# A change to a kernel

A Trainium2 kernel in raw Bass. Each change is traced through the code before it is run; then its result is given, and at the end why.

## The inputs

From the reference program:

~~~python
D_MODEL = 1024
BATCH = 1
SEQ = 512
DEPTH = 1
HEAD_DIM = 64
DIL_GROUPS = ((128, 1), (512, 4), (2048, 16))
N_DIL_GROUPS = 3
A_HEADS_PER_GROUP = 4
A_HEADS = N_DIL_GROUPS * A_HEADS_PER_GROUP
A_WIDTH = A_HEADS * HEAD_DIM
A_OUT = A_HEADS_PER_GROUP * HEAD_DIM
SB_HEADS = 8
SB_WIDTH = SB_HEADS * HEAD_DIM
BLOCK = 128
ROPE_THETA = 10000.0
MEM_LEN = 256
X_HEADS = 4
X_HEAD_DIM = 128
X_WIDTH = X_HEADS * X_HEAD_DIM
D_FF = ((8 * D_MODEL // 3 + 127) // 128) * 128
CONV_WIDTH = 3
EPS = 1e-6
IN_COLS = 3 * A_WIDTH + 3 * SB_WIDTH + 2 * D_MODEL
DEPTH_2 = 2
CHUNK = 64
N_MIXERS = 2
N_A_LAYERS = (DEPTH_2 + 1) // 2
N_B_LAYERS = DEPTH_2 // 2
N_VRES = max(N_B_LAYERS - 1, 0)
PLE_DIM = 256
D_FF_2 = 2816
RMS_EPS = 1e-6
GMLP_BLOCK = 128
GMLP_WIDTH = 2 * D_MODEL
GMLP_GROUPS = 8
GMLP_GROUP_DIM = GMLP_WIDTH // GMLP_GROUPS
LN_EPS = 1e-5
RWKV_HEAD_DIM = 64
RWKV_HEADS = D_MODEL // RWKV_HEAD_DIM
DECAY_LORA = 64
AAA_LORA = 64
MV_LORA = 32
GATE_LORA = 160
GN_EPS = 64e-5
def setup_inputs(seed=0):
    out = dict(first_inputs(seed))
    for name, value in second_inputs(seed + 1).items():
        if name != "x":
            out[name + "_2"] = value
    return out
def setup_inputs(seed=0):
    import zlib
    import numpy as np
    out = dict(_drawn_inputs(seed))
    spreads = {}
    factors = {'ln_mix_g': 3.902,
     'b_gate': 8.0,
     'ln_x_g': 8.0,
     'ln_mem_g': 8.0,
     'conv_b': 18.885,
     'a_b_in_2': 2.805,
     'b_a0_2': 2.688,
     'b_k_k_2': 64.0,
     'ln_ffn_g': 8.0}
    for name, (base, spread) in spreads.items():
        noise = np.random.default_rng([zlib.crc32(name.encode()), seed]).standard_normal(out[name].shape)
        drawn = base * np.exp(spread * noise) if base else spread * noise
        out[name] = __import__('jax').numpy.asarray(drawn.astype(out[name].dtype))
    for name, factor in factors.items():
        out[name] = (out[name] * factor).astype(out[name].dtype)
    return out
~~~

## The kernel

This version passes the check below. Parts that the changes do not touch are left out, as marked.

~~~python
from contextlib import ExitStack
import numpy as np
import concourse.bass as bass
from concourse import mybir
P = 128
T = 512
TB = T // P
D = 1024
KD = D // P
MEM = 256
FF = 2816
KF = FF // P
HALF = KF // 2
SLOT = 2048
HD = 64
# ... lines 16 to 23 left out
EPS, LN_EPS, GN_EPS = 1e-6, 1e-5, 64e-5
# ... lines 25 to 45 left out
VEC = {}
# ... lines 47 to 91 left out
class Steps:
    def __init__(self, sem, total=0):
        self.sem, self.total = sem, total
        self.base = self.per = 0
    def stage(self, per, units):
        self.base, self.per = self.total, per
        self.total += per * units
    def after(self, unit, step):
        return unit * self.per + (self.base + step)
    def before(self, unit, lag, step):
        return unit * self.per + (self.base + step - lag * self.per)
class Named(Steps):
    def __init__(self, sem, names, units, lead=False):
        Steps.__init__(self, sem, len(names) if lead else 0)
        self.names = names
        self.stage(len(names), units)
        self.next = 0
    def one(self, name):
        assert self.names[self.next % self.per] == name, (name, self.names[self.next % self.per])
        self.next += 1
        return 1
    def done(self, unit, name):
        return self.after(unit, self.names.index(name) + 1)
    def before_done(self, unit, name):
        return self.before(unit, 1, self.names.index(name) + 1)
# ... lines 117 to 120 left out
def _build(nc, io, ctx, stop):
# ... lines 122 to 138 left out
    xh = place("xh", [P, KD, T], F32R)
    xl = place("xl", [P, KD, T], F32R)
    vec = place("vec", [P, NVEC])
    const = place("const", [P, NCONST])
    rs = place("rs", [P, T])
    stats = place("stats", [P, 12])
    tmp = place("tmp", [P, 4, T])
# ... lines 146 to 148 left out
    KB = 1024
# ... lines 150 to 155 left out
    ps = ctx.enter_context(nc.psum_tensor("ps", [P, 8, T], F32))
    def table(name):
        return const[:, CONST[name]:CONST[name] + P]
    def col(name, n, count=1):
        return vec[:, VEC[name] + n:VEC[name] + n + count]
    def sem(name):
        return ctx.enter_context(nc.semaphore(name))
# ... lines 163 to 180 left out
    def load(sp, name, k, slot):
        source = io[name][k] if isinstance(k, int) else io[name][bass.ds(k, 1)].rearrange("a p w -> p (a w)")
# ... lines 183 to 199 left out
    def linear(name, kt, cols, xs, act_part=None, dve_part=None, steps=(0, 0), halves=False, token_major=0,
               last_rows=P, norms=None, sums=False):
# ... lines 202 to 218 left out
        with nc.Block(f"linear_{name}", no_gpsimd_drain=True) as block:
            @block.sync
            def _(sp):
                def body(i, u):
                    sp.wait_ge(lo_ready, i + (a + u + 1))
                    load(sp, name, i + (u + 2), (a + u) % 2)
                inside = max(count - 2, 0) // 2 * 2
                paired_loop(sp, inside, body)
                for n in range(a + inside, a + count):
                    if n + 2 < len(order):
                        sp.wait_ge(lo_ready, n + 1)
                        load(sp, *order[n + 2], n % 2)
# ... lines 231 to 258 left out
            def _(act):
                if norms:
                    norms.act(act)
                engine_loop(act, "hi", act_part)
            @block.vector
            def _(dve):
                if norms:
                    norms.dve(dve)
                if sums:
                    nc.vector.memset(rs[:, :], 0.0).then_inc(cleared.sem, 1)
                    dve.wait_ge(cleared.sem, cleared.after(0, 1))
                engine_loop(dve, "lo", dve_part)
            @block.tensor
            def _(pe):
                def multiply(u, half, m, t, fresh):
                    slot = (a + u * per + half) % 2
                    b, o = bank(u, m)
                    hi, lo = xs(t + half * kt)
# ... lines 277 to 322 left out
    x_split = lambda t: (xh[:, t, :], xl[:, t, :])
    class Pass:
        def __init__(self, number, source, gain, split=None, plain=None, onto=False, n_tok=T):
            self.source, self.gain, self.split, self.plain, self.onto, self.n_tok = source, gain, split, plain, onto, n_tok
            self.sums = ps[:, 7 - 5 * number, 0:n_tok // P]
            self.scale = ps[:, 6 - 3 * number, 0:n_tok]
            self.mean, self.root, self.inverse = (stats[:, 4 * n:4 * n + n_tok // P] for n in range(3))
            self.by = "tensor" if number else "before" if summed[0] else "vector"
            summed[0] = False
            self.at = {}
            for s, n in ((n_square, 0 if self.by == "before" else KD), (n_add, KD - 1 if self.by == "vector" else 0),
                         (n_sum, KD if self.by == "tensor" else 1), (n_mean, 1), (n_root, 1), (n_scale, 2), (n_spread, 1),
                         (n_value, KD), (n_onto, KD if onto else 0), (n_high, KD if split else 0),
                         (n_low, KD if split else 0)):
                self.at[s] = s.total
                s.total += n
# ... lines 339 to 374 left out
        def dve(self, dve):
# ... lines 376 to 393 left out
            for t in range(KD):
# ... lines 395 to 399 left out
                else:
                    value = self.scratch(2 + t % 2) if self.split else self.plain[:, t, :]
# ... lines 402 to 407 left out
        def add(self, dve, t):
            self.wait(dve, n_value, t + 1)
            nc.vector.scalar_tensor_tensor(h[:, t, :], self.scratch(2 + t % 2), vec[:, self.gain + t:self.gain + t + 1],
                                           h[:, t, :], ALU.mult, ALU.add).then_inc(n_onto.sem, 1)
        def low(self, dve, t):
            self.wait(dve, n_high, t + 1)
            hi, lo = self.split(t)
            nc.vector.tensor_tensor(lo, self.scratch(2 + t % 2), hi.bitcast(F32), ALU.subtract).then_inc(n_low.sem, 1)
    class Norms:
        def __init__(self, *passes):
            wanted = [dict(source=y, gain=g, onto=True) for y, g in pending] + list(passes)
            del pending[:]
            self.passes = [Pass(n, **p) for n, p in enumerate(wanted)]
        def act(self, act):
            for n, p in enumerate(self.passes):
                p.act(act, self.passes[n - 1] if n else None)
        def pe(self, pe):
            for p in self.passes:
                p.pe(pe)
        def dve(self, dve):
            for p in self.passes:
                p.dve(dve)
        def wait_tile(self, pe, t):
            self.passes[-1].wait_result(pe, t)
        def run(self, name):
            with nc.Block(f"norm_{name}", no_gpsimd_drain=True) as block:
                @block.scalar
                def _(act):
                    self.act(act)
                @block.tensor
                def _(pe):
                    self.pe(pe)
                @block.vector
                def _(dve):
                    self.dve(dve)
    summed = [False]
    pending = []
# ... lines 445 to 462 stand in the diff
            @block.sync
            def _(sp):
                for dst, src in pairs:
                    sp.dma_start(dst, src).then_inc(loaded, 16)
                sp.wait_ge(loaded, loads[0])
    def to_tiles(buf, blocks, scale=None):
        def part(dve, k, products, u):
            for m in range(blocks):
                dst = tile(buf, k * blocks + m)
                last = (nc.vector.tensor_copy(dst, products[m]) if scale is None else
                        nc.vector.tensor_scalar(dst, products[m], scale, None, ALU.mult))
            last.then_inc(psum_read.sem, 1)
        return part
    def onto_h(blocks):
        def part(dve, k, products, u):
            for m in range(blocks):
                dst = tile(h, k * blocks + m)
                last = nc.vector.tensor_tensor(dst, products[m], dst, ALU.add)
            last.then_inc(psum_read.sem, 1)
        return part
    def summing(move, buf, blocks):
        lag = 2 if blocks <= 2 else 1
        def dve_part(dve, k, products, u):
            move(dve, k, products, u)
            for m in range(blocks):
                dve.wait_ge(act_steps.sem, act_steps.after(k, m + 1))
                dve.wait_ge(dve_steps.sem, dve_steps.after(k, m))
                nc.vector.tensor_tensor(rs[:, :], rs[:, :], tmp[:, (u % lag * blocks + m) % 4, :],
                                        ALU.add).then_inc(dve_steps.sem, 1)
        def act_part(act, k, products, u):
            act.wait_ge(psum_read.sem, psum_read.after(k, 1))
            for m in range(blocks):
                act.wait_ge(dve_steps.sem, dve_steps.after(k, m - 3) if m >= 4 else dve_steps.before(k, lag, blocks))
                nc.scalar.activation(tmp[:, (u % lag * blocks + m) % 4, :], tile(buf, k * blocks + m),
                                     ACT.Square).then_inc(act_steps.sem, 1)
        return dict(dve_part=dve_part, act_part=act_part, steps=(blocks, blocks), sums=True)
    def to_tokens(buf, blocks):
        def part(act, k, products, u):
            src = ps[:, 4 * u:4 * u + (blocks + 1) // 2, :].rearrange("p b (t c) -> p (b t) c", c=256)
            dst = buf[:, :, k * 256:(k + 1) * 256] if isinstance(k, int) else buf[:, :, bass.ds(k * 256, 256)]
            nc.scalar.copy(dst, src).then_inc(psum_read.sem, 1)
# ... lines 504 to 507 left out
        def _(sp):
            load(sp, *order[0], 0)
            load(sp, *order[1], 1)
            sp.dma_start(h[:, :, :], io["x"]).then_inc(loaded, 16)
            sp.dma_start(vec[:, :], io["vec"]).then_inc(loaded, 16)
            sp.dma_start(const[:, :], io["const"]).then_inc(loaded, 16)
            sp.wait_ge(loaded, loads[0])
        @block.tensor
        def _(pe):
            pe.sem_inc(chunks_used, 2)
        @block.vector
        def _(dve):
            dve.sem_inc(psum_read.sem, 2)
            dve.sem_inc(dve_steps.sem, 8)
            dve.wait_ge(loaded, loads[0])
            halves = vec[:, VEC["norm"]:VEC["norm"] + 16 * KD].rearrange("p (a n) -> p a n", n=4 * KD)[:, :, KD:2 * KD]
            nc.vector.tensor_scalar(halves, halves, 0.5, None, ALU.mult)
            split_lo(dve, 0, 0, SLOT)
        @block.scalar
        def _(act):
            act.sem_inc(act_steps.sem, 8)
            split_hi(act, 0, 16, 0, SLOT)
    def done(name):
        if stop == name and pending:
            Norms().run("stop")
        return stop == name
# ... lines 534 to 541 left out
    def rotate(first_tile):
        def part(dve, k, products, u):
            one, two = products
# ... lines 545 to 560 left out
    SCALE = HD ** -0.5
# ... lines 562 to 582 left out
    with nc.Block("dilated_attention", no_gpsimd_drain=True) as block:
# ... lines 584 to 626 left out
        def _(dve):
# ... lines 628 to 653 left out
            def low(u):
                j, b = units[u]
                rows, cols = slice(HD * (j % 2), HD * (j % 2) + HD), slice(b * P, (b + 1) * P)
                dve.wait_ge(da_high.sem, da_high.after(u, 1))
                nc.vector.tensor_tensor(ya_l[rows, j // 2, cols], ps[rows, 7, 0:P], ya_h[rows, j // 2, cols].bitcast(F32),
                                        ALU.subtract).then_inc(da_low.sem, 1)
# ... lines 660 to 666 left out
        def _(act):
            def exps(u):
                n = offsets(units[u][1])[3]
                act.wait_ge(da_max.sem, da_max.after(u, 2))
                nc.scalar.activation(masked[:, u % 2, 0:n], masked[:, u % 2, 0:n], ACT.Exp, bias=stat[:, u % 2, 1:2],
                                     scale=SCALE, accum_out=stat[:, u % 2, 2:3]).then_inc(da_exp.sem, 1)
# ... lines 673 to 709 left out
    with nc.Block("stick_breaking", no_gpsimd_drain=True) as block:
# ... lines 711 to 722 left out
            def after(hd):
                pe.wait_ge(sb_cut.sem, sb_cut.after(hd, 4))
                if hd:
                    pe.wait_ge(sb_arg.sem, sb_arg.after(hd - 1, 3))
                for c in range(TB):
                    b, o = BANK[c]
                    for c2 in range(c, TB):
                        n = T - c2 * P
                        last = nc.tensor.matmul(ps[:, 3 + b, o + (c2 - c) * P:o + (c2 - c) * P + n],
                                                table("later" if c2 == c else "ones"), soft[:, SB[c2]:SB[c2] + n],
                                                start=(c2 == c), stop=(c2 == TB - 1), skip_group_check=True)
                last.then_inc(sb_after.sem, 1)
# ... lines 735 to 774 left out
        def _(dve):
            for hd in range(SBH):
# ... lines 777 to 780 left out
                nc.vector.scalar_tensor_tensor(soft[:, :], z[:, :], 0.0, keep[:, :], ALU.max,
                                               ALU.add).then_inc(sb_keep.sem, 1)
# ... lines 783 to 786 left out
                nc.vector.scalar_tensor_tensor(stick[:, :], z[:, :], 0.0, keep[:, :], ALU.min,
                                               ALU.subtract).then_inc(sb_self.sem, 1)
                dve.wait_ge(sb_self.sem, sb_self.after(hd, 1))
                dve.wait_ge(sb_after.sem, sb_after.after(hd, 1))
                for b, o, n in LINES:
                    nc.vector.tensor_tensor(stick[:, o:o + n], stick[:, o:o + n], ps[:, 3 + b, 0:n],
                                            ALU.subtract).then_inc(sb_arg.sem, 1)
                dve.wait_ge(sb_arg.sem, sb_arg.after(hd, 3))
                for c in range(TB):
                    nc.vector.tensor_tensor(stick[:, SB[c]:SB[c] + P], stick[:, SB[c]:SB[c] + P], table("causal"),
                                            ALU.add).then_inc(sb_arg.sem, 1)
                dve.wait_ge(sb_high.sem, sb_high.after(hd, 1))
                nc.vector.tensor_tensor(yb_l[lane(hd), hd // 2, :], ps[lane(hd), 6 + hd % 2, :],
                                        yb_h[lane(hd), hd // 2, :].bitcast(F32), ALU.subtract).then_inc(sb_low.sem, 1)
# ... lines 801 to 803 left out
    mix = area("mix", [P, KD, T], 64 * KB)
    def gate(act, k, products, u):
        for m in range(2):
            last = nc.scalar.activation(tile(gates, k * 2 + m), products[m], ACT.Sigmoid, bias=vcol("b_gate", k * 2 + m))
        last.then_inc(psum_read.sem, 1)
    def gated_a(dve, k, products, u):
        for m in range(KD):
            last = nc.vector.tensor_tensor(mix[:, m, :], products[m], gates[:, m, :], ALU.mult)
        last.then_inc(psum_read.sem, 1)
    def gated_b(dve, k, products, u):
        for m in range(4):
            last = nc.vector.tensor_tensor(tmp[:, m, :], products[m], gates[:, KD + 4 * k + m, :], ALU.mult)
        last.then_inc(psum_read.sem, 1)
        dve.wait_ge(psum_read.sem, psum_read.after(k, 1))
        for m in range(4):
            last = nc.vector.tensor_tensor(mix[:, 4 * k + m, :], mix[:, 4 * k + m, :], tmp[:, m, :], ALU.add)
        last.then_inc(dve_steps.sem, 1)
        dve.wait_ge(dve_steps.sem, dve_steps.after(k, 1))
# ... lines 822 to 829 stand in the diff
    mem_h, mem_l = area("mem_h", [P, KD, MEM], 8 * KB, F32R), area("mem_l", [P, KD, MEM], 16 * KB, F32R)
    xk, xv = area("xk", [P, XH, MEM], 24 * KB), area("xv", [P, 2, XH * P], 28 * KB)
    xq = area("xq", [P, XH, T], 32 * KB)
    xo_h, xo_l = area("xo_h", [P, XH, T], 40 * KB, F32R), area("xo_l", [P, XH, T], 48 * KB, F32R)
# ... lines 834 to 838 left out
    linear("xk", KD, 256, mem_split, dve_part=to_tiles(xk, 2),
           norms=split_norm(VEC["ln_mem"], mem, mem_split, n_tok=MEM))
    linear("xv", KD, 256, mem_split, act_part=to_tokens(xv, 2), token_major=2)
    linear("xq", KD, 256, x_split, dve_part=to_tiles(xq, 2), norms=split_norm(VEC["ln_x"]))
    XSCALE = P ** -0.5
# ... lines 844 to 847 left out
    with nc.Block("cross_attention", no_gpsimd_drain=True) as block:
# ... lines 849 to 899 left out
        def _(act):
            def exps(u):
# ... lines 902 to 904 left out
                nc.scalar.activation(xe[:, u % 2, :], ps[:, u % 2, 0:MEM], ACT.Exp, bias=stat[:, u % 2, 1:2],
                                     scale=XSCALE, accum_out=stat[:, u % 2, 2:3]).then_inc(da_exp.sem, 1)
# ... lines 907 to 932 left out
    def swiglu_dve(dve, k, products, u):
        dve.wait_ge(act_steps.sem, act_steps.after(k, 1))
        dve.wait_ge(dve_steps.sem, dve_steps.before(k, 2, 2))
        nc.vector.tensor_tensor(tmp[:, 2 + u, :], products[1], tmp[:, u, :], ALU.mult).then_inc(dve_steps.sem, 1)
# ... lines 937 to 941 left out
    def conv_dve(dve, k, products, u):
# ... lines 943 to 946 left out
        for side in range(2):
            nc.vector.tensor_scalar(conv[:, side, :], products[side], tap(side, 2), vcol("conv_b", k + side * KF),
                                    ALU.mult, ALU.add).then_inc(dve_steps.sem, 1)
        for back in (1, 2):
            for side in range(2):
                dve.wait_ge(dve_steps.sem, dve_steps.after(k, 2 * back - 1 + side))
                nc.vector.scalar_tensor_tensor(conv[:, side, back:T], products[side][:, 0:T - back], tap(side, 2 - back),
                                               conv[:, side, back:T], ALU.mult, ALU.add).then_inc(dve_steps.sem, 1)
        dve.wait_ge(dve_steps.sem, dve_steps.after(k, 6))
        dve.wait_ge(act_steps.sem, act_steps.after(k, 1))
        nc.vector.tensor_tensor(tmp[:, 2 + u, :], conv[:, 1, :], tmp[:, u, :], ALU.mult).then_inc(dve_steps.sem, 1)
# ... lines 958 to 960 left out
    def conv_act(act, k, products, u):
        act.wait_ge(dve_steps.sem, dve_steps.after(k, 5))
        nc.scalar.activation(tmp[:, u, :], conv[:, 0, :], ACT.Silu).then_inc(act_steps.sem, 1)
        hidden_act(act, k, u, 7)
    linear("up_c", KD, 256, x_split, act_part=conv_act, dve_part=conv_dve, steps=(2, 8),
           norms=split_norm(VEC["ln_ffn"]))
    linear("down_c", HALF, P, hid_split, halves=True, **summing(onto_h(1), h, 1))
    def gain(layer, n):
        return VEC["norm"] + (layer * 8 + n) * KD
    def feed_forward(layer, n, before=()):
        linear(f"up_{layer}{n}", KD, 256, x_split, act_part=swiglu_act, dve_part=swiglu_dve, steps=(2, 2),
               norms=split_norm(gain(layer, 4 * n), before=before))
        linear(f"down_{layer}{n}", HALF, P, hid_split, halves=True, **summing(to_tiles(ybuf, 1), ybuf, 1))
        pending.append((ybuf, gain(layer, 4 * n + 1)))
    pt = area("pt", [P, 2, T], 16 * KB)
    pt_h, pt_l = area("pt_h", [P, 2, T], 20 * KB, F32R), area("pt_l", [P, 2, T], 24 * KB, F32R)
# ... lines 977 to 983 stand in the diff
            last.then_inc(psum_read.sem, 1)
        def proj_part(dve, k, products, u):
            for m in range(KD):
# ... lines 987 to 993 stand in the diff
        v = area("v", [P, TB, GW], 0)
        rows_b, rows_g = area("rows_b", [P, GW], 32 * KB), area("rows_g", [P, GW], 40 * KB)
        s = area("s", [P, KG, T], 48 * KB)
# ... lines 997 to 1002 left out
        def v_dve(dve, k, products, u):
# ... lines 1004 to 1006 left out
            nc.vector.tensor_tensor(tmp[:, 2 * u:2 * u + 2, :].rearrange("p b (t c) -> p (b t) c", c=256), src,
                                    bias.unsqueeze(1).broadcast_to([P, TB, 256]), ALU.add).then_inc(psum_read.sem, 1)
# ... lines 1009 to 1013 left out
        linear("gv", KD, 256, x_split, act_part=v_act, dve_part=v_dve, steps=(1, 0), token_major=TB,
               norms=split_norm(gain(0, 2)))
# ... lines 1016 to 1020 left out
        with nc.Block("gmlp_mix", no_gpsimd_drain=True) as block:
            @block.vector
            def _(dve):
                nc.vector.memset(ws[64:P, :, 0:64], 0.0).then_inc(g_mask.sem, 1)
                for b in range(TB):
                    nc.vector.tensor_reduce(vs[:, b, 0:1], v[:, b, :], AX.X, ALU.add).then_inc(g_mean.sem, 1)
# ... lines 1027 to 1029 left out
                    nc.vector.tensor_scalar(v[:, b, :], v[:, b, :], vs[:, b, 1:2], None,
                                            ALU.subtract).then_inc(g_mean.sem, 1)
                for b in range(TB):
                    dve.wait_ge(g_sq.sem, g_sq.after(b, 1))
                    nc.vector.tensor_scalar(vs[:, b, 3:4], vs[:, b, 2:3], 1.0 / GW, LN_EPS, ALU.mult,
                                            ALU.add).then_inc(g_scale.sem, 1)
                    dve.wait_ge(g_root.sem, g_root.after(b, 1))
                    nc.vector.reciprocal(vs[:, b, 5:6], vs[:, b, 4:5]).then_inc(g_scale.sem, 1)
# ... lines 1038 to 1047 left out
            def _(act):
                for b in range(TB):
                    act.wait_ge(g_mean.sem, g_mean.after(b, 3))
                    if b:
                        act.wait_ge(g_sq.sem, g_sq.after(b - 1, 1))
                    nc.scalar.activation(tmp[:, :, :].rearrange("p a t -> p (a t)"), v[:, b, :], ACT.Square,
                                         accum_out=vs[:, b, 2:3]).then_inc(g_sq.sem, 1)
                for b in range(TB):
                    act.wait_ge(g_scale.sem, g_scale.after(b, 1))
                    nc.scalar.activation(vs[:, b, 4:5], vs[:, b, 3:4], ACT.Sqrt).then_inc(g_root.sem, 1)
            @block.tensor
            def _(pe):
                pe.wait_ge(g_mask.sem, g_mask.after(0, 1))
                pe.wait_ge(g_done.sem, g_done.after(TB - 1, 2))
                for m in range(KG):
                    if m >= 8:
                        pe.wait_ge(g_bias.sem, g_bias.after(m - 8, 1))
                    for b in range(TB):
                        last = nc.tensor.matmul(ps[:, m % 8, b * P:(b + 1) * P], v[:, b, m * P:(m + 1) * P],
                                                ws[:, m // 2, :], start=True, stop=True, skip_group_check=True)
                    last.then_inc(g_mix.sem, 1)
# ... lines 1069 to 1091 left out
    feed_forward(0, 0, before=[dict(source=h, gain=VEC["ln_f"], plain=h)])
# ... lines 1093 to 1102 left out
    def rwkv():
        hn, dx = area("hn", [P, KD, T], 0), area("dx", [P, KD, T], 16 * KB)
        sg, ag = area("sg", [P, KD, T], 0), area("ag", [P, KD, T], 16 * KB)
        r, k, v = (area(name, [P, KD, T], at_ * KB) for name, at_ in (("r", 32), ("k", 48), ("v", 64)))
        lora = area("lora", [P, 4, T], 64 * KB)
        lh, ll = area("lh", [P, 4, T], 80 * KB, F32R), area("ll", [P, 4, T], 72 * KB, F32R)
        gl_h, gl_l = area("gl_h", [P, 2, T], 84 * KB, F32R), area("gl_l", [P, 2, T], 88 * KB, F32R)
        Norms(dict(source=h, gain=gain(1, 2), plain=hn)).run("rwkv")
        x_ready, x_high, x_used = roles("mixed_ready", "mixed_high", "mixed_used")
        with nc.Block("time_shift", no_gpsimd_drain=True) as block:
            @block.vector
            def _(dve):
# ... lines 1115 to 1143 stand in the diff
                    last = nc.scalar.activation(lora[0:n, first_tile + m, :], products[m][0:n], func)
                    last.then_inc(act_steps.sem, 1)
                act.wait_ge(act_steps.sem, act_steps.after(unit, len(rows)))
                act.sem_inc(psum_read.sem, 1)
                for m, n in enumerate(rows):
                    dst = lh[0:n, first_tile + m, :] if len(rows) == 1 else gl_h[0:n, m, :]
                    last = nc.scalar.copy(dst, lora[0:n, first_tile + m, :])
                last.then_inc(act_steps.sem, 1)
            def dve_part(dve, unit, products, u):
                dve.wait_ge(act_steps.sem, act_steps.after(unit, len(rows) + 1))
                for m, n in enumerate(rows):
                    hi = lh[0:n, first_tile + m, :] if len(rows) == 1 else gl_h[0:n, m, :]
# ... lines 1156 to 1172 stand in the diff
                    last = nc.scalar.activation(buf[:, m, :], products[m], ACT.Sigmoid, bias=col(bias, m))
                last.then_inc(psum_read.sem, 1)
# ... lines 1175 to 1181 stand in the diff
        x_area = place("x_area", [P, 16, T], offset=x_at)
        other = 1 - first["lora_g2"] % 2
        spare_h = place("spare_h", [P, 4, T], offset=wh_at + other * SLOT * 4)
        spare_l = place("spare_l", [P, 4, T], offset=wl_at + other * SLOT * 4)
        scratch = [x[:, n, :] for x, count in ((x_area, 16), (tmp, 4), (spare_h, 4), (spare_l, 4)) for n in range(count)]
        (e_kk, e_norm, e_sum, e_w, e_wi, e_wx, e_k2, e_rkr, t_a, t_b, t_k, t_r, t_v, ab_t, ab, rb_t, ak_t, rk_t, a_tok,
         b_tok, k_tok, v_tok, x_, xt_, z_, lv_, akv, u0, a_new) = scratch + [rs[:, :]]
# ... lines 1189 to 1191 left out
        ev = Named(sem("operands_vector"), ["kk", "sum", "before", "kscale", "k2", "rkr", "bonus", "cap", "inverse_norm",
                                            "unit_kk", "a", "ka", "b", "k", "r", "r_kept"], KD, lead=True)
        ea = Named(sem("operands_scalar"), ["square", "w", "wi", "wx", "v", "root", "wc"], KD, lead=True)
        et = Named(sem("operands_tensor"), ["norms", "bonuses"], KD, lead=True)
        vs = Named(sem("pair_vector"), ["ab_t", "ab", "x0", "x1", "xt0", "xt1", "lv1", "lv2", "ak_t", "add1", "addt1",
                                        "lv3", "rk_t", "add2", "addt2", "lv4", "add3", "addt3", "lv5", "add4", "addt4",
                                        "rb_t", "add5", "r_new", "m", "n"], KD, lead=True)
        as_ = Named(sem("pair_scalar"), ["b_tok", "a_tok", "z1", "k_tok", "v_tok", "z2", "z3", "akv", "z4", "z5", "u0",
                                         "a_new", "y0"], KD, lead=True)
        tp = Named(sem("pair_tensor"), ["ab_t", "ab", "b_tok", "a_tok", "z1", "ak_t", "rk_t", "dx1", "dxt1", "k_tok", "v_tok",
# ... lines 1202 to 1231 left out
        with nc.Block("rwkv_pairs", no_gpsimd_drain=True) as block:
            @block.vector
            def _(dve):
# ... lines 1235 to 1246 left out
                    mark(nc.vector.tensor_tensor(e_wx, e_sum, tile(sg, m), ALU.subtract), ev, "before")
# ... lines 1248 to 1276 left out
                def pair(m, more):
# ... lines 1278 to 1287 left out
                    def add(n):
# ... lines 1289 to 1395 left out
                    nc.tensor.matmul(ps[:, bank[name], :], table("heads"), x, start=True,
                                     stop=True).then_inc(et.sem, et.one(name))
# ... lines 1398 to 1504 left out
        with nc.Block("rwkv_chain", no_gpsimd_drain=True) as block:
            @block.vector
            def _(dve):
                nc.vector.tensor_copy(state[:, :, :], ag[:, :, 0:C]).then_inc(c_state.sem, 1)
                for c in range(1, NC):
                    at_ = slice(c * C, (c + 1) * C)
                    dve.wait_ge(c_m.sem, c_m.after(c - 1, 1))
                    if c + 1 < NC:
                        nc.vector.tensor_tensor(state[:, :, :], ps[:, 2 + c % 2, :].rearrange("p (m i) -> p m i", m=KD),
                                                wc[:, :, c:c + 1].broadcast_to([P, KD, C]), ALU.mult).then_inc(c_part.sem, 1)
                        dve.wait_ge(c_part.sem, c_part.after(c - 1, 1))
                        nc.vector.tensor_tensor(state[:, :, :], state[:, :, :], ag[:, :, at_],
                                                ALU.add).then_inc(c_state.sem, 1)
                    nc.vector.tensor_tensor(k[:, :, at_], ps[:, c % 2, :].rearrange("p (m t) -> p m t", m=KD), k[:, :, at_],
                                            ALU.add).then_inc(c_read.sem, 1)
            @block.tensor
            def _(pe):
                for c in range(1, NC):
# ... lines 1523 to 1526 left out
                    for m in range(KD):
                        for e in range(2):
                            rows = slice(HD * e, HD * e + HD)
                            nc.tensor.matmul(ps[rows, 2 + c % 2, m * C:(m + 1) * C], sg[rows, m, at_], state[rows, m, :],
                                             start=True, stop=True, skip_group_check=True)
                    for m in range(KD):
                        for e in range(2):
                            rows = slice(HD * e, HD * e + HD)
                            last = nc.tensor.matmul(ps[rows, c % 2, m * C:(m + 1) * C], state[rows, m, :], r[rows, m, at_],
                                                    start=True, stop=True, skip_group_check=True)
                    last.then_inc(c_m.sem, 1)
        c_part.total -= 2
        c_state.total -= 1
        c_y.total -= NC
# ... lines 1541 to 1590 stand in the diff
    if done("rwkv"):
        return finish_with(ctx, nc, io, h[:, :, :], stored)
    feed_forward(1, 1)
    embed(1)
    Norms().run("last")
    finish_with(ctx, nc, io, h[:, :, :], stored)
def finish_with(ctx, nc, io, result, stored):
    with nc.Block("store") as block:
        @block.sync
        def _(sp):
            sp.dma_start(io["out"][:, 0:result.shape[1], :], result).then_inc(stored, 16)
            sp.wait_ge(stored, 16)
# ... lines 1603 to 1619 left out
    for layer in range(2):
# ... lines 1621 to 1642 left out
def kernel(**inputs):
# ... lines 1644 to 1647 left out
    io = {name: nc.dram_tensor(f"in_{name}", a.shape, F32, kind="ExternalInput").ap() for name, a in arrays.items()}
    io["out"] = nc.dram_tensor("result", (P, KD, T), F32, kind="ExternalOutput").ap()
# ... lines 1650 to 1652 left out
~~~

## The check

Each version is built for the chip and then run in the instruction-level simulator with its race detector on. The run must end, and the outputs must be finite and agree with the reference within bounds. A version can fail by a data race, a semaphore race, a deadlock, NaN or inf, wrong values, a read of memory that it has not written, or a refusal by the build. The simulator fills memory that was never written with NaN and refuses most reads of bytes that still belong to an earlier tile. The race detector takes semaphore waits and drains, with what follows from them, as order. Queue order serves between TensorE's matmuls and transposes, except in the row-tile case below; on another engine it does not order a compute instruction's write after an earlier compute instruction's read, whatever the distance. It also counts as data races, when nothing orders them, two engines on one PSUM bank and 32-partition quadrant, reads included; two matmuls from different row tiles of one tiling mode into one bank and quadrant; and two Pool instructions in which different Q7 cores both read or both write the same 16 partitions, the cores being counted from each operand's start partition. A wait on an engine's compute instruction covers its earlier compute instructions. Most reads of SBUF or PSUM bytes last written under another tensor's name are refused, padding included.

## Change 1, to the kernel above

~~~diff
--- before.py
+++ after.py
@@ -445,18 +445,24 @@
     def split_norm(gain, source=None, split=x_split, n_tok=T, before=()):
         return Norms(*before, dict(source=h if source is None else source, gain=gain, split=split, n_tok=n_tok))
     s_high, s_low = roles("split_highs", "split_lows")
-    def split_tiles(source, n, split, name):
-        s_high.stage(n, 1)
-        with nc.Block(f"split_{name}", no_gpsimd_drain=True) as block:
-            @block.scalar
-            def _(act):
-                for t in range(n):
-                    nc.scalar.copy(split(t)[0], source[:, t, :]).then_inc(s_high.sem, 1)
-            @block.vector
-            def _(dve):
-                for t in range(n):
-                    dve.wait_ge(s_high.sem, s_high.after(0, t + 1))
-                    nc.vector.tensor_tensor(split(t)[1], source[:, t, :], split(t)[0].bitcast(F32), ALU.subtract)
+    class Halves:
+        def __init__(self, source, n, split):
+            self.source, self.n, self.split = source, n, split
+            s_high.stage(n, 1)
+            s_low.stage(n, 1)
+            self.base = s_high.base
+        def act(self, act):
+            for t in range(self.n):
+                nc.scalar.copy(self.split(t)[0], self.source[:, t, :]).then_inc(s_high.sem, 1)
+        def pe(self, pe):
+            pass
+        def dve(self, dve):
+            for t in range(self.n):
+                dve.wait_ge(s_high.sem, self.base + t + 1)
+                hi, lo = self.split(t)
+                nc.vector.tensor_tensor(lo, self.source[:, t, :], hi.bitcast(F32), ALU.subtract).then_inc(s_low.sem, 1)
+        def wait_tile(self, pe, t):
+            pe.wait_ge(s_low.sem, self.base + t + 1)
     def fetch(pairs, name):
         loads[0] += 16 * len(pairs)
         with nc.Block(f"fetch_{name}", no_gpsimd_drain=True) as block:
@@ -822,8 +828,7 @@
     linear("gates", KD, 256, x_split, act_part=gate)
     linear("branch_a", 2, D, lambda t: (ya_h[:, t, :], ya_l[:, t, :]), dve_part=gated_a)
     linear("branch_b", 4, 512, lambda t: (yb_h[:, t, :], yb_l[:, t, :]), dve_part=gated_b, steps=(0, 1))
-    split_tiles(mix, KD, x_split, "mix")
-    linear("w_out", KD, 256, x_split, dve_part=onto_h(2))
+    linear("w_out", KD, 256, x_split, norms=Halves(mix, KD, x_split), dve_part=onto_h(2))
     if done("mix"):
         return finish_with(ctx, nc, io, h[:, :, :], stored)
     mem = area("mem", [P, KD, MEM], 0)
@@ -977,7 +982,6 @@
     pgate = area("pgate", [P, KD, T], 0)
     def embed(layer):
         fetch([(pt[:, :, :], io[f"p{layer}"])], f"p{layer}")
-        split_tiles(pt, 2, lambda t: (pt_h[:, t, :], pt_l[:, t, :]), f"p{layer}")
         def gate_part(act, k, products, u):
             for m in range(2):
                 last = nc.scalar.activation(tile(pgate, k * 2 + m), products[m], ACT.Sigmoid)
@@ -987,7 +991,8 @@
                 last = nc.vector.tensor_tensor(ybuf[:, m, :], products[m], pgate[:, m, :], ALU.mult)
             last.then_inc(psum_read.sem, 1)
         linear(f"ple_gate{layer}", KD, 256, x_split, act_part=gate_part, norms=split_norm(gain(layer, 6)))
-        linear(f"ple_proj{layer}", 2, D, lambda t: (pt_h[:, t, :], pt_l[:, t, :]),
+        pt_split = lambda t: (pt_h[:, t, :], pt_l[:, t, :])
+        linear(f"ple_proj{layer}", 2, D, pt_split, norms=Halves(pt, 2, pt_split),
                **summing(proj_part, ybuf, KD))
         pending.append((ybuf, gain(layer, 7)))
     def gmlp():
@@ -1115,29 +1120,33 @@
                 for t in range(KD):
                     nc.vector.tensor_tensor(dx[:, t, 1:T], hn[:, t, 0:T - 1], hn[:, t, 1:T], ALU.subtract)
                     nc.vector.tensor_scalar(dx[:, t, 0:1], hn[:, t, 0:1], -1.0, None, ALU.mult)
-        def mix(n):
-            for s in (x_ready, x_high, x_used):
-                s.stage(KD, 1)
-            with nc.Block(f"mix_{n}", no_gpsimd_drain=True) as block:
-                @block.vector
-                def _(dve):
-                    def low(t):
-                        dve.wait_ge(x_high.sem, x_high.after(0, t + 1))
-                        nc.vector.tensor_tensor(xl[:, t, :], tmp[:, t % 4, :], xh[:, t, :].bitcast(F32),
-                                                ALU.subtract).then_inc(x_used.sem, 1)
-                    for t in range(KD):
-                        if t >= 4:
-                            dve.wait_ge(x_used.sem, x_used.after(0, t - 3))
-                        nc.vector.scalar_tensor_tensor(tmp[:, t % 4, :], dx[:, t, :], col("mu", n * KD + t), hn[:, t, :],
-                                                       ALU.mult, ALU.add).then_inc(x_ready.sem, 1)
-                        if t:
-                            low(t - 1)
-                    low(KD - 1)
-                @block.scalar
-                def _(act):
-                    for t in range(KD):
-                        act.wait_ge(x_ready.sem, x_ready.after(0, t + 1))
-                        nc.scalar.copy(xh[:, t, :], tmp[:, t % 4, :]).then_inc(x_high.sem, 1)
+        class Mix:
+            def __init__(self, n):
+                self.n = n
+                for s in (x_ready, x_high, x_used):
+                    s.stage(KD, 1)
+                self.base = x_ready.base
+            def act(self, act):
+                for t in range(KD):
+                    act.wait_ge(x_ready.sem, self.base + t + 1)
+                    nc.scalar.copy(xh[:, t, :], tmp[:, t % 4, :]).then_inc(x_high.sem, 1)
+            def pe(self, pe):
+                pass
+            def dve(self, dve):
+                def low(t):
+                    dve.wait_ge(x_high.sem, self.base + t + 1)
+                    nc.vector.tensor_tensor(xl[:, t, :], tmp[:, t % 4, :], xh[:, t, :].bitcast(F32),
+                                            ALU.subtract).then_inc(x_used.sem, 1)
+                for t in range(KD):
+                    if t >= 4:
+                        dve.wait_ge(x_used.sem, self.base + t - 3)
+                    nc.vector.scalar_tensor_tensor(tmp[:, t % 4, :], dx[:, t, :], col("mu", self.n * KD + t), hn[:, t, :],
+                                                   ALU.mult, ALU.add).then_inc(x_ready.sem, 1)
+                    if t:
+                        low(t - 1)
+                low(KD - 1)
+            def wait_tile(self, pe, t):
+                pe.wait_ge(x_used.sem, self.base + t + 1)
         def squash(func, first_tile, rows):
             def act_part(act, unit, products, u):
                 for m, n in enumerate(rows):
@@ -1156,17 +1165,11 @@
                     lo = ll[0:n, first_tile + m, :] if len(rows) == 1 else gl_l[0:n, m, :]
                     nc.vector.tensor_tensor(lo, lora[0:n, first_tile + m, :], hi.bitcast(F32), ALU.subtract)
             return {"act_part": act_part, "dve_part": dve_part, "steps": (len(rows) + 1, 0)}
-        mix(3)
-        linear("lora_w", KD, 64, x_split, **squash(ACT.Tanh, 0, (64,)))
-        mix(4)
-        linear("lora_a", KD, 64, x_split, **squash(ACT.Copy, 1, (64,)))
-        mix(5)
-        linear("lora_g", KD, 160, x_split, **squash(ACT.Sigmoid, 2, (P, 32)))
-        mix(0)
-        linear("rr", KD, 256, x_split, dve_part=to_tiles(r, 2))
-        mix(1)
-        linear("rk", KD, 256, x_split, dve_part=to_tiles(k, 2))
-        mix(2)
+        linear("lora_w", KD, 64, x_split, norms=Mix(3), **squash(ACT.Tanh, 0, (64,)))
+        linear("lora_a", KD, 64, x_split, norms=Mix(4), **squash(ACT.Copy, 1, (64,)))
+        linear("lora_g", KD, 160, x_split, norms=Mix(5), **squash(ACT.Sigmoid, 2, (P, 32)))
+        linear("rr", KD, 256, x_split, norms=Mix(0), dve_part=to_tiles(r, 2))
+        linear("rk", KD, 256, x_split, norms=Mix(1), dve_part=to_tiles(k, 2))
         def sigmoid_to(buf, bias):
             def part(act, unit, products, u):
                 for m in range(KD):
@@ -1175,7 +1178,7 @@
             return part
         linear("lora_w2", 1, D, lambda t: (lh[:, 0, :], ll[:, 0, :]), act_part=sigmoid_to(sg, "w0"), last_rows=64)
         linear("lora_a2", 1, D, lambda t: (lh[:, 1, :], ll[:, 1, :]), act_part=sigmoid_to(ag, "a0"), last_rows=64)
-        linear("rv", KD, 256, x_split, dve_part=to_tiles(v, 2))
+        linear("rv", KD, 256, x_split, norms=Mix(2), dve_part=to_tiles(v, 2))
         if done("rkv"):
             return True
         DECAY = float(np.exp(-0.5))
@@ -1541,50 +1544,88 @@
         c_m.total -= 1
         c_read.total -= 1
         linear("lora_g2", 2, D, lambda t: (gl_h[:, t, :], gl_l[:, t, :]), dve_part=to_tiles(r, KD), last_rows=32)
-        gn = Named(sem("head_norm_vector"), ["centred", "scale", "inverse", "scaled", "affine", "value", "out", "low"], KD)
-        ga = Named(sem("head_norm_scalar"), ["square", "root", "high"], KD)
-        gt = Named(sem("head_norm_tensor"), ["mean", "var"], KD)
-        with nc.Block("rwkv_output", no_gpsimd_drain=True) as block:
-            @block.tensor
-            def _(pe):
+        class HeadNorms:
+            centre = Named(sem("heads_centred"), ["centred", "scale"], KD)
+            gate = Named(sem("heads_gated"), ["inverse", "scaled", "value", "out", "low"], KD)
+            root = Named(sem("heads_scalar"), ["square", "root"], KD)
+            high = Named(sem("heads_split"), ["high"], KD)
+            sums = Named(sem("heads_sums"), ["mean", "var"], KD)
+            def mean(self, m):
+                return ps[:, 2 + m % 2, :]
+            def var(self, m):
+                return ps[:, 6 + m % 2, :]
+            def y(self, m):
+                return tmp[:, m % 2, :]
+            def spread(self, m):
+                return tmp[:, 2 + m % 2, :]
+            def pe(self, pe):
+                def mean(m):
+                    if m >= 2:
+                        pe.wait_ge(self.centre.sem, self.centre.done(m - 2, "centred"))
+                    nc.tensor.matmul(self.mean(m), table("heads"), k[:, m, :], start=True,
+                                     stop=True).then_inc(self.sums.sem, 1)
+                mean(0)
                 for m in range(KD):
+                    pe.wait_ge(self.root.sem, self.root.done(m, "square"))
                     if m >= 2:
-                        pe.wait_ge(gn.sem, gn.done(m - 2, "scale"))
-                    nc.tensor.matmul(ps[:, m % 2, :], table("heads"), k[:, m, :], start=True, stop=True).then_inc(gt.sem, 1)
-                    pe.wait_ge(ga.sem, ga.done(m, "square"))
-                    nc.tensor.matmul(ps[:, 2 + m % 2, :], table("heads"), tmp[:, 2 + m % 2, :], start=True,
-                                     stop=True).then_inc(gt.sem, 1)
-            @block.scalar
-            def _(act):
+                        pe.wait_ge(self.centre.sem, self.centre.done(m - 2, "scale"))
+                    nc.tensor.matmul(self.var(m), table("heads"), self.spread(m), start=True,
+                                     stop=True).then_inc(self.sums.sem, 1)
+                    if m + 1 < KD:
+                        mean(m + 1)
+            def act(self, act):
+                def square(m):
+                    act.wait_ge(self.centre.sem, self.centre.done(m, "centred"))
+                    if m >= 2:
+                        act.wait_ge(self.gate.sem, self.gate.done(m - 2, "scaled"))
+                    nc.scalar.activation(self.spread(m), self.y(m), ACT.Square).then_inc(self.root.sem, 1)
+                def root(m):
+                    act.wait_ge(self.centre.sem, self.centre.done(m, "scale"))
+                    nc.scalar.activation(self.spread(m), self.spread(m), ACT.Sqrt).then_inc(self.root.sem, 1)
+                square(0)
+                root(0)
                 for m in range(KD):
-                    act.wait_ge(gn.sem, gn.done(m, "centred"))
-                    nc.scalar.activation(tmp[:, 2 + m % 2, :], tmp[:, m % 2, :], ACT.Square).then_inc(ga.sem, 1)
-                    act.wait_ge(gn.sem, gn.done(m, "scale"))
-                    nc.scalar.activation(rs[:, :], rs[:, :], ACT.Sqrt).then_inc(ga.sem, 1)
-                    act.wait_ge(gn.sem, gn.done(m, "out"))
-                    nc.scalar.copy(xh[:, m, :], tmp[:, m % 2, :]).then_inc(ga.sem, 1)
-            @block.vector
-            def _(dve):
+                    if m + 1 < KD:
+                        square(m + 1)
+                    act.wait_ge(self.gate.sem, self.gate.done(m, "out"))
+                    nc.scalar.copy(xh[:, m, :], self.y(m)).then_inc(self.high.sem, 1)
+                    if m + 1 < KD:
+                        root(m + 1)
+            def dve(self, dve):
+                def centred(m):
+                    dve.wait_ge(self.sums.sem, self.sums.done(m, "mean"))
+                    if m >= 2:
+                        dve.wait_ge(self.gate.sem, self.gate.done(m - 2, "low"))
+                    nc.vector.scalar_tensor_tensor(self.y(m), self.mean(m), -1.0 / HD, k[:, m, :], ALU.mult,
+                                                   ALU.add).then_inc(self.centre.sem, 1)
+                def scale(m):
+                    dve.wait_ge(self.sums.sem, self.sums.done(m, "var"))
+                    nc.vector.tensor_scalar(self.spread(m), self.var(m), 1.0 / HD, GN_EPS, ALU.mult,
+                                            ALU.add).then_inc(self.centre.sem, 1)
+                centred(0)
+                scale(0)
                 for m in range(KD):
-                    y = tmp[:, m % 2, :]
-                    def step(ins, name):
-                        ins.then_inc(gn.sem, gn.one(name))
-                        dve.wait_ge(gn.sem, gn.done(m, name))
-                    dve.wait_ge(gt.sem, gt.done(m, "mean"))
-                    step(nc.vector.scalar_tensor_tensor(y, ps[:, m % 2, :], -1.0 / HD, k[:, m, :], ALU.mult, ALU.add),
-                         "centred")
-                    dve.wait_ge(gt.sem, gt.done(m, "var"))
-                    step(nc.vector.tensor_scalar(rs[:, :], ps[:, 2 + m % 2, :], 1.0 / HD, GN_EPS, ALU.mult, ALU.add),
-                         "scale")
-                    dve.wait_ge(ga.sem, ga.done(m, "root"))
-                    step(nc.vector.reciprocal(rs[:, :], rs[:, :]), "inverse")
-                    step(nc.vector.tensor_tensor(y, y, rs[:, :], ALU.mult), "scaled")
-                    step(nc.vector.tensor_scalar(y, y, col("lnx_g", m), col("lnx_b", m), ALU.mult, ALU.add), "affine")
-                    step(nc.vector.tensor_tensor(y, y, v[:, m, :], ALU.add), "value")
-                    step(nc.vector.tensor_tensor(y, y, r[:, m, :], ALU.mult), "out")
-                    dve.wait_ge(ga.sem, ga.done(m, "high"))
-                    step(nc.vector.tensor_tensor(xl[:, m, :], y, xh[:, m, :].bitcast(F32), ALU.subtract), "low")
-        linear("rout", KD, 256, x_split, **summing(to_tiles(sg, 2), sg, 2))
+                    y = self.y(m)
+                    dve.wait_ge(self.root.sem, self.root.done(m, "root"))
+                    nc.vector.reciprocal(self.spread(m), self.spread(m)).then_inc(self.gate.sem, 1)
+                    if m + 1 < KD:
+                        centred(m + 1)
+                    dve.wait_ge(self.gate.sem, self.gate.done(m, "inverse"))
+                    nc.vector.scalar_tensor_tensor(y, y, col("lnx_g", m), self.spread(m), ALU.mult,
+                                                   ALU.mult).then_inc(self.gate.sem, 1)
+                    dve.wait_ge(self.gate.sem, self.gate.done(m, "scaled"))
+                    nc.vector.scalar_tensor_tensor(y, y, col("lnx_b", m), v[:, m, :], ALU.add,
+                                                   ALU.add).then_inc(self.gate.sem, 1)
+                    dve.wait_ge(self.gate.sem, self.gate.done(m, "value"))
+                    nc.vector.tensor_tensor(y, y, r[:, m, :], ALU.mult).then_inc(self.gate.sem, 1)
+                    if m + 1 < KD:
+                        scale(m + 1)
+                    dve.wait_ge(self.high.sem, self.high.done(m, "high"))
+                    nc.vector.tensor_tensor(xl[:, m, :], y, xh[:, m, :].bitcast(F32),
+                                            ALU.subtract).then_inc(self.gate.sem, 1)
+            def wait_tile(self, pe, t):
+                pe.wait_ge(self.gate.sem, self.gate.done(t, "low"))
+        linear("rout", KD, 256, x_split, norms=HeadNorms(), **summing(to_tiles(sg, 2), sg, 2))
         pending.append((sg, gain(1, 3)))
     if rwkv():
         return finish_with(ctx, nc, io, h[:, :, :], stored)
~~~

### Trace

1. The hunks, in order.
   - `split_tiles` (a block of its own) becomes class `Halves`: ACT writes `split(t)[0]` with `s_high`, DVE writes `split(t)[1]` with `s_low`, PE waits on `s_low`.
   - `w_out` gets `norms=Halves(mix, KD, x_split)`.
   - `embed` drops the early split of `pt`; `ple_proj` gets `Halves(pt, 2, pt_split)`.
   - `mix(n)` becomes class `Mix`, with the same `tmp`, `xh`, `xl`, `hn`, `dx` and semaphores `x_ready`, `x_high`, `x_used`.
   - The calls `mix(3)`, `mix(4)`, `mix(5)`, `mix(0)`, `mix(1)` fold into `lora_w`, `lora_a`, `lora_g`, `rr`, `rk`. The call `mix(2)` disappears from before `lora_w2`, and `rv` gets `norms=Mix(2)`.
   - `rwkv_output` becomes `HeadNorms` inside `rout`: banks 2, 3 for means, 6, 7 for variances, `tmp[0..1]` for y, `tmp[2..3]` for the spread, and five new semaphores.

2. `Halves` counts. Both `s_high` and `s_low` are staged by n, and `self.base` is taken from `s_high`. For `w_out` with base 0, ACT raises `s_high` to 1..8; DVE at t=0 waits for 1, at t=3 for 4, at t=7 for 8, then raises `s_low` likewise. PE waits `self.base + t + 1` on `s_low`. Does that also cover the high half? DVE's low subtraction follows a wait on ACT's copy of the same tile, so it does. For `ple_proj` the base is 8 and the waits are 9 and 10. The shared base holds provided no unprinted line advances one of the two semaphores alone; none printed does.

3. `Halves(pt, ...)` now runs after `ple_gate`. Do `pt`, `pt_h`, `pt_l` survive? `pgate` spans 0..16 KiB, `pt` 16..20, `pt_h` 20..24, `pt_l` 24..28. `gate_part` writes only `pgate`. The pending norm in `ple_gate` reads `ybuf` after `pt` has been fetched, which already needed the two apart. The offset of `ybuf` is left out. `ple_proj` fills eight PSUM tiles, and `Halves.pe` is `pass`, so it adds no bank use.

4. `Mix` counts and slots. `x_ready`, `x_high`, `x_used` are each staged by 8 per instance. DVE: t=0 writes `tmp[0]`; t=1 writes `tmp[1]` then `low(0)`; t=4 waits for `x_used` at base+1, which is `low(0)` complete, and that itself waited for ACT's copy from `tmp[0]`. At t=7 the wait is base+4, freeing `tmp[3]`. `low(7)` closes the run at base+8. PE's wait of base+t+1 on `x_used` covers `xl` and, through `x_high`, `xh`. Its internal order is sound.

5. What source bytes does each `Mix` read? The operation is `scalar_tensor_tensor(tmp[:, t % 4, :], dx[:, t, :], col("mu", ...), hn[:, t, :], ...)`. The areas are `hn, dx = area("hn", [P, KD, T], 0), area("dx", [P, KD, T], 16 * KB)` and `sg, ag = area("sg", [P, KD, T], 0), area("ag", [P, KD, T], 16 * KB)`. One area of 8 × 512 fp32 is 16,384 bytes per partition. So `hn` and `sg` both occupy 0..16 KiB, and `dx` and `ag` both occupy 16..32 KiB.

6. The writers of those bytes before each read.
   - `lora_w`, `lora_a`, `lora_g` write `lora` (64..72), `ll` (72..80), `lh` (80..84), `gl_h` (84..88) and `gl_l` (88..92). None touches 0..32.
   - `rr` writes `r` at 32..48 and `rk` writes `k` at 48..64. None touches 0..32.
   - `lora_w2` runs `sigmoid_to(sg, "w0")`, which activates into `buf[:, m, :]` for m=0..7, hence all of 0..16 KiB under the name `sg`.
   - `lora_a2` runs `sigmoid_to(ag, "a0")`, hence all of 16..32 KiB under the name `ag`.

7. The old order was `mix(2)`, then `lora_w2`, `lora_a2`, `rv`. The two small products take `lh` and `ll`, not `xh` and `xl`, so the split of mix 2 stayed intact for `rv` while `hn` and `dx` died. The new order is `lora_w2`, `lora_a2`, then `rv` with `norms=Mix(2)`. Could the construction of `Mix(2)` compute anything early? `__init__` only stages counters; the reads are emitted in `dve`, which the `rv` block calls. Its first operation, t=0, reads `dx[:, 0, :]` at 16..18 KiB, last written as `ag[:, 0, :]`, and `hn[:, 0, :]` at 0..2 KiB, last written as `sg[:, 0, :]`. Nothing rewrites `hn` or `dx` between. This is a read of bytes belonging to another tensor, on every schedule. Block boundaries order the accesses, so it is not a race.

8. Is `rv` itself placed so late for a reason? `v` is at 64..80 KiB, over `lora` and `ll`, which `lora_w2` and `lora_a2` consume. That explains `rv` being last, but gives no cover to the moved mix.

9. `HeadNorms` order of increments. `centre` goes centred0, scale0, centred1, scale1; `gate` goes inverse, scaled, value, out, low per m; `root` goes square0, root0, square1, root1; `sums` goes mean, var per m. All match `done`. For m=0, DVE needs mean1 before scaled0; PE issues mean1 after var0 without a further wait. `scale(1)` needs var1, which needs square1, which ACT issues before waiting for out0. For m=1, `centred(2)` needs mean2 and low0, both available. The last trip skips m+1. No cycle appears.

10. `HeadNorms` storage. `square(m)` waits for `scaled(m-2)` before reusing the spread; `centred(m)` waits for `low(m-2)` before reusing y; `mean(m)` waits for `centred(m-2)` and `var(m)` for `scale(m-2)`, which keeps PE off a bank still being read, the bank rule the Trainium skill's PSUM page gives. The `bank` function is left out; `4 * u` in `to_tokens` suggests products in 0, 1 and 4, 5, clear of 2, 3, 6, 7. Each variance operation takes one PSUM input. The later summing writes of `tmp` wait on `psum_read`, raised by DVE after `low(7)`. The algebra, y·g·inverse, plus b plus v, times r, is unchanged.

11. Weighing. `Halves`, the other five `Mix` uses and `HeadNorms` trace clean on the printed lines. The certain fault is `Mix(2)` in `rv`: it reads `dx` and `hn` after `ag` and `sg` have taken the same bytes. Wrong values would follow, but the refusal of a read of another tensor's bytes should be met first, at the first vector operation of `rv`.

Verdict before the run: it reads memory that it has not written, or goes out of bounds (chance of passing: 3 in 100).

### Result

The version read memory that it had not written, or went out of bounds.

~~~text
RuntimeError: Attempt to read data for sbuf tensor dx_62_11384 (id: 67) accessed memory that's potentially conflicting with
  - ag_64_11386 (line 132, 
~~~

## Trying a fix

Step 7 found it: `Mix(2)` in `rv` reads `dx` after `lora_a2`. The message names `dx_62_11384` (id 67) and conflicting `ag_64_11386`; line 132 belongs to `ag`, and the text stops there. The repair must mix before `sg` and `ag` are written, yet keep `v` after `ll`'s use.

~~~diff
--- before.py
+++ after.py
@@ -1177,7 +1177,8 @@
                 last.then_inc(psum_read.sem, 1)
             return part
-        linear("lora_w2", 1, D, lambda t: (lh[:, 0, :], ll[:, 0, :]), act_part=sigmoid_to(sg, "w0"), last_rows=64)
+        linear("lora_w2", 1, D, lambda t: (lh[:, 0, :], ll[:, 0, :]), norms=Mix(2), act_part=sigmoid_to(sg, "w0"),
+               last_rows=64)
         linear("lora_a2", 1, D, lambda t: (lh[:, 1, :], ll[:, 1, :]), act_part=sigmoid_to(ag, "a0"), last_rows=64)
-        linear("rv", KD, 256, x_split, norms=Mix(2), dve_part=to_tiles(v, 2))
+        linear("rv", KD, 256, x_split, dve_part=to_tiles(v, 2))
         if done("rkv"):
             return True
~~~

Inside `lora_w2`, ACT's `norms.act` waits for `x_ready` at base + 8 before `engine_loop` can write `sg`, so every read of `hn` and `dx` is over. `xh` and `xl` then stay intact through `lora_a2` for `rv`. The counts keep their sequence. The likely PE wait on tile 0 is harmless. The risks are left-out lines of `linear` and a hidden fault in `HeadNorms`, which traces clean, so passing is likely. Chance of passing: 87 in 100.

The patched version passed the check.

The run confirms that mixing before the sigmoids cures the fault; the patched version was not run on a chip. Mix 2 stays folded into a product, but no longer overlaps `rv`. Its PE wait in `lora_w2`, which multiplies only `lh` and `ll`, is a guess at left-out lines; if it is there, it adds unneeded order. The patch is one hunk with two edits, and they ran only together; with `Mix(2)` left in `rv` as well, the late read would remain.

## Why change 1 failed

The deciding rule is in the check: most reads of SBUF or PSUM bytes last written under another tensor's name are refused, as this read of `dx` was. Before change 1, `mix(2)` stood in its own block ahead of both sigmoid products, so `hn` and `dx` were read first. A chip would be harmed too: by the code, mix 2 would be computed from sigmoid outputs, giving a wrong `v` (not run).

The trace in hindsight. The verdict before the run was right. Steps 5 to 7 decided it, and step 7 named the very pair, `dx` under `ag`. Step 6 is false in "`ll` (72..80)" as written bytes: only tiles 0 and 1 are written, 72..76 KiB, since `lora_g` writes `gl_l`. Step 8 is false in "`lora` and `ll`, which `lora_w2` and `lora_a2` consume": these products take `lh` and `ll`; `lora` is read inside `squash`. Step 10's product banks were a guess from `to_tokens`, as `bank` is left out, and step 3 left the offset of `ybuf` open. Step 2 gives one base, 8, for `ple_proj`, but `stage` adds n at each use: if the left-out lines call `embed(0)` before `embed(1)`, the second use has base 10 and waits for 11 and 12. The patched version keeps `Halves`, the other `Mix` uses and `HeadNorms` unchanged and passes, which settles those doubts for the simulator only.

To carry over. When a preparation block is folded into the product that uses its result, list what runs between the old and new places, and check by byte offset whether any of it writes the preparation's source areas, under whatever name, or reads or writes its destinations.
